# A change to a kernel

A Trainium2 kernel in raw Bass. Each change is traced through the code before it is run; then its result is given, and at the end why.

## The inputs

From the reference program:

~~~python
D_MODEL = 1024
BATCH = 1
SEQ = 512
DEPTH = 1
HEAD_DIM = 64
Q_BLOCK = 128
NSA_Q_HEADS = 8
NSA_KV_GROUPS = 2
NSA_HPG = NSA_Q_HEADS // NSA_KV_GROUPS
CMP_BLOCK = 32
CMP_STRIDE = 16
CMP_HIDDEN = 4 * HEAD_DIM
SLC_BLOCK = 64
N_SELECT = 16
N_LOCAL_FORCED = 2
WIN = 512
DIL_PATTERNS = ((128, 1), (512, 4), (2048, 16))
DIL_HPG = 4
DIL_HEADS = DIL_HPG * len(DIL_PATTERNS)
REL_BUCKETS = 32
REL_MAX_DIST = 2048
N_HEADS_TOTAL = NSA_Q_HEADS + DIL_HEADS
D_FF = 2816
EPS = 1e-6
NEG = -1e30
BIG = 1e30
NSA_Q_W = NSA_Q_HEADS * HEAD_DIM
NSA_KV_W = NSA_KV_GROUPS * HEAD_DIM
DIL_W = DIL_HEADS * HEAD_DIM
PROJ_WIDTHS = (NSA_Q_W, NSA_KV_W, NSA_KV_W, NSA_KV_W, NSA_KV_W, NSA_KV_W, NSA_KV_W,
               3 * NSA_Q_HEADS, DIL_W, DIL_W, DIL_W, D_MODEL, D_MODEL)
PROJ_WIDTH = sum(PROJ_WIDTHS)
BRANCH_A_W = NSA_Q_W
BRANCH_B_W = DIL_HPG * HEAD_DIM
kernel_name = "hybrid_nsa_dilated_macaron_block"
_drawn_inputs = setup_inputs
def setup_inputs(seed: int = 0) -> dict:
    key = jax.random.key(seed)
    ks = jax.random.split(key, 24)
    def w(k, shape, fan_in):
        return jax.random.normal(k, shape, jnp.float32) * fan_in ** -0.5
    def gain(k):
        return 1.0 + 0.05 * jax.random.normal(k, (DEPTH, D_MODEL), jnp.float32)
    L = DEPTH
    return {
        "x": jax.random.normal(ks[0], (BATCH, SEQ, D_MODEL), jnp.float32),
        "ffn1_norm_pre": gain(ks[1]),
        "ffn1_w_gu": w(ks[2], (L, D_MODEL, 2 * D_FF), D_MODEL),
        "ffn1_w_down": w(ks[3], (L, D_FF, D_MODEL), D_FF),
        "ffn1_norm_post": gain(ks[4]),
        "mix_norm_pre": gain(ks[5]),
        "w_in": w(ks[6], (L, D_MODEL, PROJ_WIDTH), D_MODEL),
        "cmp_pos_k": 0.1 * jax.random.normal(ks[7], (L, CMP_BLOCK, HEAD_DIM), jnp.float32),
        "cmp_w1_k": w(ks[8], (L, CMP_BLOCK * HEAD_DIM, CMP_HIDDEN), CMP_BLOCK * HEAD_DIM),
        "cmp_w2_k": w(ks[9], (L, CMP_HIDDEN, HEAD_DIM), CMP_HIDDEN),
        "cmp_pos_v": 0.1 * jax.random.normal(ks[10], (L, CMP_BLOCK, HEAD_DIM), jnp.float32),
        "cmp_w1_v": w(ks[11], (L, CMP_BLOCK * HEAD_DIM, CMP_HIDDEN), CMP_BLOCK * HEAD_DIM),
        "cmp_w2_v": w(ks[12], (L, CMP_HIDDEN, HEAD_DIM), CMP_HIDDEN),
        "w_branch_nsa": w(ks[13], (L, BRANCH_A_W, D_MODEL), BRANCH_A_W),
        "w_branch_dil": w(ks[14], (L, BRANCH_B_W, D_MODEL), BRANCH_B_W),
        "w_out": w(ks[15], (L, D_MODEL, D_MODEL), D_MODEL),
        "mix_norm_post": gain(ks[16]),
        "ffn2_norm_pre": gain(ks[17]),
        "ffn2_w_gu": w(ks[18], (L, D_MODEL, 2 * D_FF), D_MODEL),
        "ffn2_w_down": w(ks[19], (L, D_FF, D_MODEL), D_FF),
        "ffn2_norm_post": gain(ks[20]),
        "rel_bias": 0.1 * jax.random.normal(ks[21], (REL_BUCKETS, N_HEADS_TOTAL), jnp.float32),
    }
def setup_inputs(seed=0):
    import zlib
    import numpy as np
    out = dict(_drawn_inputs(seed))
    spreads = {}
    factors = {'cmp_pos_k': 5.941, 'ffn2_norm_post': 3.745}
    for name, (base, spread) in spreads.items():
        noise = np.random.default_rng([zlib.crc32(name.encode()), seed]).standard_normal(out[name].shape)
        drawn = base * np.exp(spread * noise) if base else spread * noise
        out[name] = __import__('jax').numpy.asarray(drawn.astype(out[name].dtype))
    for name, factor in factors.items():
        out[name] = (out[name] * factor).astype(out[name].dtype)
    return out
~~~

## The kernel

This version passes the check below. Parts that the changes do not touch are left out, as marked.

~~~python
import math
import concourse.bass as bass
import numpy as np
from concourse import mybir
F32 = mybir.dt.float32
F32R = mybir.dt.float32r
ALU = mybir.AluOpType
ACT = mybir.ActivationFunctionType
AX_X = mybir.AxisListType.X
P = 128
S, D, F = 512, 1024, 2816
NT = S // P
KD = D // P
KF = F // P
HD = 64
NSA_H, NSA_G, HPG = 8, 2, 4
DIL_H, SLOTS = 12, 4
CB, CS = 32, 16
NCMP = (S - CB) // CS + 1
CPAD = 32
BUCKETS, MAX_DIST = 32, 2048
EPS = 1e-6
SCALE = HD ** -0.5
MASKED = 1e30
BIGGEST = 3e38
QN = 0
KCMP, VCMP, KSLC, VSLC, KWIN, VWIN = (NSA_H * HD + i * NSA_G * HD for i in range(6))
GN = NSA_H * HD + 6 * NSA_G * HD
QD = GN + 3 * NSA_H
KDL = QD + DIL_H * HD
VDL = KDL + DIL_H * HD
GA = VDL + DIL_H * HD
GB = GA + D
DIL_KEYS = 2 * P
NSA_W = 640
CMP_W = 1024
D0_W = 384
D12_W = 256
NSA_AT, CMP_AT = 0, NSA_W
# ... lines 40 to 42 left out
TAB_W = D2_AT + D12_W
assert TAB_W == 5 * S
BIAS_PARTS = ((0, 1), (2, 3, 4))
BIAS_BANKS = (4, 5, 6, 4, 5)
CMP_ZERO = CB - 1 + CS * (CPAD - 1)
W = 2048
UP, DOWN = KF, KF // 2
FFN1 = 0
PROJ = FFN1 + UP + DOWN
NPROJ, NV, NCOMP = 10, 4, 4
MIX = PROJ + NPROJ
GATE = MIX + NV + NCOMP
NGATE = 8
BDIL = GATE + NGATE
BNSA = BDIL + 1
OUT = BNSA + 2
FFN2 = OUT + 4
STEPS = FFN2 + UP + DOWN
PAIR_PROJ = UP
PAIR_GATE = PAIR_PROJ + NV
PAIR_FFN2 = PAIR_GATE + NGATE
def bucket(d):
    d = np.maximum(d, 0)
    exact = BUCKETS // 2
    large = exact + (np.log(np.maximum(d, exact).astype(np.float32) / np.float32(exact))
                     / np.float32(math.log(MAX_DIST / exact)) * (BUCKETS - exact)).astype(np.int32)
    return np.where(d < exact, d, np.minimum(large, BUCKETS - 1))
# ... lines 70 to 103 left out
def place(row):
    kind, _, t, _ = row
    return (t // 2 * 2 if t % 2 else 4 + t // 2) + (kind == "w") * (1 if t % 2 else 2)
def layer_kernel(nc, x, g1_pre, w1_gu, w1_down, g1_post, gm_pre, w_in, pos_k, cw1_k, cw2_k,
                 pos_v, cw1_v, cw2_v, w_bn, w_bd, w_out, gm_post, g2_pre, w2_gu, w2_down, g2_post,
                 rel, onehot, out):
    DIL, CMP, NSA = units()
    NDU, NNU = len(DIL), len(NSA)
    N0 = NDU + NT
    K = 1024
    ARENA = 207 * K
    base = (nc.sbuf_base + 31) // 32 * 32
    nc.alloc_sbuf_tensor("arena", [P, ARENA], mybir.dt.uint8)
    def at(name, offset, shape, dt=F32):
        return nc.alloc_sbuf_tensor_at(name, [P] + shape, dt, offset=base + offset)
# ... lines 119 to 124 left out
    R = 96 * K
    Y = R + 88 * K
    SM = Y + 16 * K
# ... lines 128 to 146 left out
    v_all = at("v_all", R + 40 * K, [NT, D])
# ... lines 148 to 161 left out
    vb_lo = at("vb_lo", R + 76 * K, [16, 64], F32R)
    blk = at("blk", R + 80 * K, [16, 64])
    kb_hi = at("kb_hi", R + 84 * K, [16, 64], F32R)
    kb_lo = at("kb_lo", R + 88 * K, [16, 64], F32R)
    pair_k = at("pair_k", R + 92 * K, [NSA_G, S])
    pair_v = at("pair_v", R + 96 * K, [NSA_G, S])
    hid_row = at("hid_row", R + 80 * K, [2, 2, P])
    gates_row = at("gates_row", R + 96 * K, [S])
    vc_diag = at("vc_diag", R + 100 * K + 128, [NSA_G, HPG * HD])
    gates = at("gates", R + 102 * K + 128, [NT, NSA_H, 3])
    f_nsa = at("f_nsa", R + 102 * K + 512, [2, 8])
    f_c = at("f_c", R + 102 * K + 640, [NT, 8])
    nm_c = at("nm_c", R + 102 * K + 768, [2, 8])
# ... lines 175 to 189 left out
    o = [SM]
    def small(name, shape, dt=F32):
        t = at(name, o[0], shape, dt)
        o[0] += (4 * int(np.prod(shape)) + 31) // 32 * 32
        assert o[0] <= ARENA
        return t
    sq = small("sq", [S])
    acc = small("acc", [S])
    rb = at("rb", SM, [S])
# ... lines 199 to 201 left out
    ones = small("ones", [P])
# ... lines 203 to 205 left out
    rstd = small("rstd", [NT])
# ... lines 207 to 209 left out
    stat_d = small("stat_d", [16])
    c_p = small("c_p", [4, 2, SLOTS])
    c_n = small("c_n", [NT, 2, SLOTS])
    valid = small("valid", [1])
    warm = small("warm", [1])
    x_ss = small("x_ss", [NT])
    rstd_s = small("rstd_s", [4])
    kc_pad = small("kc_pad", [2 * NSA_G, CPAD])
    ps = nc.alloc_psum_tensor("ps", [P, 8, S], F32)
    vec_dram = nc.dram_tensor("bias_by_distance", [20, TAB_W], F32, kind="Internal").ap()
    rep_n = nc.dram_tensor("bias_rows_sparse", [P, NSA_H, NSA_W], F32, kind="Internal").ap()
    rep_d0 = nc.dram_tensor("bias_rows_dense", [P, SLOTS, D0_W], F32, kind="Internal").ap()
    rep_d1 = nc.dram_tensor("bias_rows_strided4", [P, SLOTS, D12_W], F32, kind="Internal").ap()
    rep_d2 = nc.dram_tensor("bias_rows_strided16", [P, SLOTS, D12_W], F32, kind="Internal").ap()
    rep_c = nc.dram_tensor("bias_rows_compressed", [CPAD, NSA_H, CMP_W], F32, kind="Internal").ap()
    st_dram = nc.dram_tensor("dilated_stats", [S, 16], F32, kind="Internal").ap()
    c_dram = nc.dram_tensor("dilated_weights", [S, 8], F32, kind="Internal").ap()
    sem = lambda name: nc.alloc_semaphore(name)
    raw_loaded = [sem("raw_loaded0"), sem("raw_loaded1")]
    hi_half, g1_loaded = sem("hi_half"), sem("g1_loaded")
    xfT_done, xf_copied, y_copied, o_ready = sem("xfT_done"), sem("xf_copied"), sem("y_copied"), sem("o_ready")
    g_scaled, up_scaled, x_summed = sem("g_scaled"), sem("up_scaled"), sem("x_summed")
# ... lines 232 to 236 left out
    xT_done = sem("xT_done")
    act_read, dve_read = sem("act_read"), sem("dve_read")
    h_ready, hhi_ready, hlo_ready = sem("h_ready"), sem("hhi_ready"), sem("hlo_ready")
    y_done, y_squared, y_summed = sem("y_done"), sem("y_squared"), sem("y_summed")
    ss_done, sd_ready, rstd_ready, rb_ready = sem("ss_done"), sem("sd_ready"), sem("rstd_ready"), sem("rb_ready")
    x_scaled, x_new, x_new_pool, x_squared = sem("x_scaled"), sem("x_new"), sem("x_new_pool"), sem("x_squared")
    xhi_ready, xlo_ready, gates_scaled, gn_scaled, rstd_s_done = (
        sem("xhi_ready"), sem("xlo_ready"), sem("gates_scaled"), sem("gn_scaled"), sem("rstd_s_done"))
    rstd_s_ready = sem("rstd_s_ready")
    oT_done, out_stored = sem("oT_done"), sem("out_stored")
    biases_loaded, bias_n_loaded, cmp_loaded = sem("biases_loaded"), sem("bias_n_loaded"), sem("cmp_loaded")
    wg_loaded, wg_hi_ready, wg_lo_ready = sem("wg_loaded"), sem("wg_hi_ready"), sem("wg_lo_ready")
    gn_done, gates_ready = sem("gn_done"), sem("gates_ready")
    pairs_loaded, blk_ready, bhi_ready, blo_ready = [sem("pair_k_loaded"), sem("pair_v_loaded")], sem("blk_ready"), sem("bhi_ready"), sem("blo_ready")
    hid_ready, c2_done, kc_ready = sem("hid_ready"), sem("c2_done"), sem("kc_ready")
    hidT_done, hidT_ready, g_row_ready, gT_done = sem("hidT_done"), sem("hidT_ready"), sem("g_row_ready"), sem("gT_done")
    s_done, s_biased, p_ready, pT_done, pT_ready, o_read = (
        sem("s_done"), sem("s_biased"), sem("p_ready"), sem("pT_done"), sem("pT_ready"), sem("o_read"))
    yc_ready = sem("yc_ready")
    stats_stored, stats_loaded, e_in, e_ready, c_ready, c_stored, c_loaded = (
        sem("stats_stored"), sem("stats_loaded"), sem("e_in"), sem("e_ready"), sem("c_ready"), sem("c_stored"), sem("c_loaded"))
    w2_loaded = sem("w2_loaded")
    cT_gains = sem("gains_transposed")
    gains_ready = sem("gains_ready")
    o_nsa_read = sem("o_nsa_read")
    pv_done = sem("pv_done")
    odil_scaled, ydT_done, yd_summed, ydhi_ready, ydlo_ready = (
        sem("odil_scaled"), sem("ydT_done"), sem("yd_summed"), sem("ydhi_ready"), sem("ydlo_ready"))
    y_nsa_ready, ynT_done, ynhi_ready, ynlo_ready = sem("y_nsa_ready"), sem("ynT_done"), sem("ynhi_ready"), sem("ynlo_ready")
# ... lines 266 to 271 left out
    MODES = ((0, 0), (0, 1), (1, 0))
# ... lines 273 to 275 left out
    def stat_dil(row):
        _, j, t, _ = row
        g, slot = j // SLOTS, j % SLOTS
        if g == 0:
            return st_0[:, t, 0, slot:slot + 1], st_0[:, t, 1, slot:slot + 1]
        return (st_p[:, t, 2 * (g - 1), slot:slot + 1], st_p[:, t, 2 * (g - 1) + 1, slot:slot + 1])
    def stat_nsa(turn):
        def of(row):
            i = 8 * (turn % 2) + place(row)
            return stat_m[:, i:i + 1], stat_d[:, i:i + 1]
        return of
    def stats_of(u):
        return stat_dil if u < NDU else stat_nsa((u - N0) // 5)
    def paired_views(dst, c):
        out = []
        for h in range(2):
            to = dst[:, c % 2, :].rearrange("p (k h g d) -> p k h g d", h=2, g=2, d=HD)[:, :, h]
            of = ring_raw[:, c % 2, :].rearrange("p (k g h d) -> p k g h d", h=2, g=2, d=HD)[:, :, :, h]
            out.append((to, of))
        return out
    def y_event(p, m):
        if p == 1:
            return (w_used, OUT + m // 2 + 1) if m % 2 else (y_done, KD - 1 + m // 2 + 1)
        first, end = (0, PROJ) if p == 0 else (KD - 1 + 4, STEPS)
        return (y_done, first + m + 1) if m < KD - 1 else (w_used, end)
    FIN = (((0, 4, 0), (1, 5, 0), (2, 6, 0)), ((3, 4, 1), (4, 5, 2)), ((5, 4, 4), (6, 5, 5), (7, 6, 5)))
    def xlo_event(r, m):
        return xlo_ready, KD * r + m + 1
    def x_event(r, m):
        if r in (1, 2):
            return x_new_pool, KD * (r - 1) + m + 1
        return x_new, m + 1
    def square_of(p, m):
        return acc if m == 0 else sq if m % 2 else sq_mix if p == 1 else sq_ffn
    def b_event(m):
        return (b_done, m + 1) if m < KD - 1 else (w_used, BDIL + 1)
    def a_event(m):
        return (a_done, m + 1 - m // 4) if m % 4 < 3 else (w_used, BNSA + m // 4 + 1)
    ALL = DIL + CMP + NSA
    NU = len(ALL)
    block = nc.Block()
    with block:
        @block.sync
        def _(sp):
            for t in range(NT):
                sp.dma_start(x_tok[:, t, :], x[t * P:t * P + P, :]).then_inc(x_loaded[t], 16)
            def load(i, c, first, second):
                if not (isinstance(i, int) and 2 * i + c < 2):
                    sp.wait_ge(lo_ready, 2 * i + (c - 1))
                for dst, src in (first, second):
                    sp.dma_start(dst, src).then_inc(raw_loaded[c % 2], 16)
            def view(c, inner):
                return ring_raw[:, c % 2, :].rearrange("p (k c) -> p k c", c=inner)
            def load_up(w_gu, base, i, u):
                v = view(base + u, 256)
                load(i, base + u,
                     (v[:, :, 0:P], by_k(w_gu[:, bass.ds(i * (2 * P) + u * P, P)])),
                     (v[:, :, P:256], by_k(w_gu[:, bass.ds(i * (2 * P) + (u * P + F), P)])))
            def load_down(w_down, base, i, u):
                v = view(base + u, D)
                load(i, base + u, (v[:, 0, :], w_down[bass.ds(i * (4 * P) + 2 * u * P, P), :]),
                     (v[:, 1, :], w_down[bass.ds(i * (4 * P) + (2 * u + 1) * P, P), :]))
            def load_cols(n, w, c0):
                v = view(n, 256)
                src = by_k(w[:, c0:c0 + 256])
                load(0, n, (v[:, 0:4, :], src[:, 0:4, :]), (v[:, 4:8, :], src[:, 4:8, :]))
            def load_two(n, w, c0, c1):
                v = view(n, 256)
                load(0, n, (v[:, :, 0:P], by_k(w[:, c0:c0 + P])), (v[:, :, P:256], by_k(w[:, c1:c1 + P])))
            def load_ffn(w_gu, w_down, base):
                for u in range(2):
                    load_up(w_gu, base, 0, u)
                with sp.Fori(1, UP // 2) as i:
                    for u in range(2):
                        load_up(w_gu, base, i, u)
                load_down(w_down, base + UP, 0, 0)
                with sp.Fori(0, (DOWN - 1) // 2) as i:
                    for u in range(1, 3):
                        load_down(w_down, base + UP, i, u)
# ... lines 355 to 358 left out
            load_two(PROJ + 3, w_in, KSLC, KWIN)
            for i in range(3):
                load_cols(PROJ + 4 + i, w_in, QD + 256 * i)
            for i in range(3):
                load_cols(PROJ + 7 + i, w_in, KDL + 256 * i)
            for i, w1 in enumerate((cw1_k, cw1_k, cw1_v, cw1_v)):
                if i == 0:
                    load_two(MIX, w_in, VSLC, VWIN)
                else:
                    load_cols(MIX + 2 * i, w_in, VDL + 256 * (i - 1))
                load_cols(MIX + 2 * i + 1, w1[(i % 2) * D:(i % 2) * D + D, :], 0)
            for i in range(NGATE):
                load_cols(GATE + i, w_in, GA + 256 * i)
            v = view(BDIL, D)
            load(0, BDIL, (v[:, 0, :], w_bd[0:P, :]), (v[:, 1, :], w_bd[P:2 * P, :]))
            for i in range(2):
# ... lines 375 to 385 left out
        def _(pool):
            pool.memset(ident[:, :], 0.0).then_inc(consts, 1)
            pool.memset(ones[:, :], 1.0).then_inc(consts, 1)
            pool.memset(eps[:, :], EPS).then_inc(consts, 1)
            pool.memset(valid[:, :], 1.0).then_inc(consts, 1)
# ... lines 391 to 397 left out
            def add_y(r):
                for m in range(KD):
                    pool.wait_ge(x_scaled, KD * (r - 1) + m + 1)
                    pool.tensor_tensor(xres[:, m, :], xres[:, m, :], ysb[:, m, :], ALU.add).then_inc(x_new_pool, 1)
            def sum_squares(r):
                for m in range(1, KD):
                    pool.wait_ge(x_squared, KD * (r - 1) + m + 1)
                    if m > 1:
                        pool.wait_ge(x_summed, (KD - 1) * (r - 1) + m - 1)
                    pool.tensor_tensor(acc[:, :], x_sq[:, 0, :] if m == 1 else acc[:, :], x_sq[:, m, :],
                                       ALU.add).then_inc(x_summed, 1)
# ... lines 409 to 418 left out
            def spread(rows, step, first, width):
                n, heads, w = rows.shape
                return bass.AP(tensor=rows.tensor, offset=first, ap=[[heads * w - step, n], [w, heads], [1, width]])
            add_y(1)
            sum_squares(1)
            pool.wait_ge(w_used, PROJ)
            pool.dma_start(wg_raw[:, :, :], by_k(w_in[:, GN:GN + 24])).then_inc(wg_loaded, 16)
            for dst, w2 in ((w2k[:, :, 0, :], cw2_k), (w2k[:, :, 1, :], cw2_k), (w2v[:, :, :], cw2_v)):
                pool.dma_start(dst, w2.rearrange("(c p) d -> p c d", p=P)).then_inc(w2_loaded, 16)
# ... lines 428 to 430 left out
            for g in range(NSA_G):
                for h in range(HPG):
                    src = bass.AP(tensor=rep_c.tensor, offset=(g * HPG + h) * CMP_W + CMP_ZERO - (CB - 1),
                                  ap=[[NSA_H * CMP_W - CS, CPAD], [1, S]])
                    pool.dma_start(bias_cT[h * CPAD:(h + 1) * CPAD, g, :], src).then_inc(cmp_loaded, 16)
            pool.wait_ge(dve_read, 3)
            for i, pair in enumerate((pair_k, pair_v)):
                for g in range(NSA_G):
                    src = kv4[g * HD:g * HD + HD, i, :]
                    pool.dma_start(pair[0:HD, g, :], src).then_inc(pairs_loaded[i], 16)
                    pool.dma_start(pair[HD:P, g, 0:S - 1], src[:, 1:S]).then_inc(pairs_loaded[i], 16)
            pool.wait_ge(s_done, NDU)
            pool.dma_start(bias_n[:, :, :], spread(rep_n, 1, P - 1, S)).then_inc(bias_n_loaded, 16)
            pool.wait_ge(p_ready, NDU)
            pool.dma_start(st_dram.rearrange("(l r) c -> l (r c)", r=4),
                           st_p[:, :, :, :].rearrange("p a b c -> p (a b c)")).then_inc(stats_stored, 16)
            pool.wait_ge(stats_stored, 16)
            pool.dma_start(st_n[:, :, :, :].rearrange("p t a b -> p t (a b)"),
# ... lines 449 to 457 left out
            for g in range(3):
                for r in range(4):
                    c = e_n[:, 0, r, :] if g == 0 else c_p[:, r, g - 1, :]
                    pool.tensor_tensor(o_dil[:, g, r, :, :], o_dil[:, g, r, :, :],
                                       c.unsqueeze(2).broadcast_to([P, SLOTS, HD]), ALU.mult).then_inc(odil_scaled, 1)
            add_y(2)
            sum_squares(2)
        @block.scalar
        def _(act):
            def hi(i, c, paired=False):
                act.wait_ge(raw_loaded[c % 2], 32 * i + 32 * (c // 2 + 1))
                if not (isinstance(i, int) and 2 * i + c < 2):
                    act.wait_ge(w_used, 2 * i + (c - 1))
                for dst, src in paired_views(ring_hi, c) if paired else [(ring_hi[:, c % 2, :], ring_raw[:, c % 2, :])]:
                    e = act.activation(dst, src, ACT.Copy)
                e.then_inc(hi_ready, 1)
            def hi_halves(n):
                act.wait_ge(raw_loaded[n % 2], 32 * (n // 2 + 1))
                act.wait_ge(w_used, n - 1)
                for half, done in ((slice(0, W // 2), hi_half), (slice(W // 2, W), hi_ready)):
                    act.activation(ring_hi[:, n % 2, half], ring_raw[:, n % 2, half], ACT.Copy).then_inc(done, 1)
            def root(i):
                act.wait_ge(ss_done, i)
                act.activation(sd[:, :], ps[:, 7 if i == 5 else 4 if i % 2 else 6, 0:S:P], ACT.Sqrt, scale=1.0 / D,
                               bias=eps[:, :]).then_inc(sd_ready, 1)
            def warm_root():
                act.wait_ge(consts, 6)
                act.activation(warm[:, :], eps[:, :], ACT.Sqrt, scale=1.0 / D, bias=eps[:, :])
            def round_x(r, g, chunks=range(KD)):
                for m in chunks:
                    act.wait_ge(*x_event(r, m))
                    act.activation(xn_hi[:, m, :], xres[:, m, :], ACT.Copy, scale=gains[:, g, m:m + 1]).then_inc(xhi_ready, 1)
                    if r:
                        act.activation(x_sq[:, m, :], xres[:, m, :], ACT.Square).then_inc(x_squared, 1)
            def take_y(p, m):
                if m == 0:
                    warm_root()
                act.wait_ge(*y_event(p, m))
                if m >= 3:
                    act.wait_ge(y_summed, (KD - 2) * p + m - 2)
                act.activation(square_of(p, m)[:, :], ps[:, m, :], ACT.Square).then_inc(y_squared, 1)
                if p == 2:
                    act.activation(y_gained[:, m, :], ps[:, m, :], ACT.Copy, scale=gains[:, 5, m:m + 1]).then_inc(y_copied, 1)
                else:
                    act.activation(ysb[:, m, :], ps[:, m, :], ACT.Copy)
            def copy_x(part):
                for j, bank, copies in FIN[part]:
                    act.wait_ge(xfT_done, j + 1)
                    act.activation(x_fin[j // NT][:, j % NT, :], ps[:, bank, :], ACT.Copy).then_inc(xf_copied, 1)
            def ffn(base, pair0, h0, p):
                def up(i, u):
                    act.wait_ge(g_scaled, 2 * i + (h0 + u + 1))
                    act.activation(silu_g[:, u, :], silu_g[:, u, :], ACT.Silu).then_inc(act_read, 1)
                    if p == 2 and isinstance(i, int) and u == 1:
                        copy_x(2)
                    if not (isinstance(i, int) and 2 * i + u == 0):
                        hi(i, base + u + 2)
                    act.wait_ge(h_ready, 2 * i + (h0 + u + 1))
                    act.activation(hT_hi[:, bass.ds(i * (2 * S) + u * S, S)], h_f32[:, u, :], ACT.Copy).then_inc(hhi_ready, 1)
                if p:
                    copy_x(0)
# ... lines 519 to 522 left out
                for u in range(2):
                    up(0, u)
                    for c in BIAS_PARTS[u] if p == 0 else ():
                        act.wait_ge(vec_mm, c + 1)
                        act.activation(bias_vec[0:20, c * S:c * S + S], ps[0:20, BIAS_BANKS[c], :], ACT.Copy,
                                       scale=-1.0).then_inc(vec_copied, 1)
                with act.Fori(1, UP // 2) as i:
                    for u in range(2):
# ... lines 531 to 555 left out
            act.wait_ge(x_sums, NT)
            act.activation(sd[:, :], x_ss[:, :], ACT.Sqrt, scale=1.0 / D, bias=eps[:, :]).then_inc(sd_ready, 1)
            hi(0, 1)
            ffn(FFN1, 0, 0, 0)
# ... lines 560 to 563 left out
            for i in range(NPROJ):
# ... lines 565 to 567 left out
                if i == 1:
                    act.wait_ge(wg_loaded, 16)
                    act.activation(wg_hi[:, :, :], wg_raw[:, :, :], ACT.Copy).then_inc(wg_hi_ready, 1)
                if i in (6, 8):
                    act.wait_ge(blk_ready, 2 if i == 6 else 4)
                    act.activation((kb_hi if i == 6 else vb_hi)[:, :, :], blk[:, :, :], ACT.Copy).then_inc(bhi_ready, 1)
            for i in range(NV):
                n = MIX + 2 * i
                act.wait_ge(w_used, n + 1)
                hi_halves(n + 2)
                if i == 2:
                    act.wait_ge(rstd_s_ready, 1)
                for t in range(2):
                    e = act.activation(v_all[:, t, 256 * i:256 * i + 256], ps[:, 2 * ((MIX + i) % 2), t * 256:t * 256 + 256],
                                       ACT.Copy, scale=(rstd if i < 2 else rstd_s)[:, t:t + 1])
                e.then_inc(act_read, 1)
                act.wait_ge(w_used, n + 2)
                hi_halves(n + 3)
                if i % 2:
                    act.activation(hid_row[0:64, i // 2, :, :].rearrange("p c j -> p (c j)"), ps[0:64, 4 + i // 2, 0:256],
                                   ACT.Silu).then_inc(hid_ready, 1)
            def exps(u):
# ... lines 590 to 594 left out
                if NDU <= u < N0:
                    act.activation(p_sb[:, u % 2, 0:256], s_sb[:, u % 2, 0:256], ACT.Exp, scale=-1.0).then_inc(p_ready, 1)
                    return
                c0 = 0
# ... lines 599 to 605 left out
            def take_o(u):
                act.wait_ge(pv_done, u + 1)
                _, j, r0, _ = ALL[u][0]
                rows = len(ALL[u])
                act.activation(o_dil[:, j // SLOTS, r0:r0 + rows, j % SLOTS, :],
                               heads2(ps[:, 5 + u % 2, 0:HD * rows]), ACT.Copy).then_inc(o_read, 1)
            for u in range(NU):
                exps(u)
                if u == 5:
                    act.wait_ge(gn_scaled, 1)
                    act.activation(gates_row[0:24, :], gates_row[0:24, :], ACT.Sigmoid).then_inc(g_row_ready, 1)
                if 3 <= u < NDU + 3:
                    take_o(u - 3)
                if u == N0 + 8:
                    act.wait_ge(e_in, 1)
                    act.activation(e_n[:, :, :, :], e_n[:, :, :, :], ACT.Exp, scale=-1.0).then_inc(e_ready, 1)
            act.wait_ge(y_nsa_ready, 1)
            for i in range(NGATE):
                n = GATE + i
                act.wait_ge(gates_scaled, i + 1)
                both = sig[:, 2 * i:2 * i + 2, :].rearrange("p a b -> p (a b)")
                act.activation(both, both, ACT.Sigmoid).then_inc(act_read, 1)
                hi(0, n + 2)
                if i == 4:
                    for c in range(2):
                        act.wait_ge(yd_summed, 3 * (c + 1))
                        act.activation(yd_hi[:, c, :], yd[:, c, :], ACT.Copy).then_inc(ydhi_ready, 1)
                if i == 6:
                    for c in range(4):
                        act.wait_ge(ynT_done, c + 1)
                        act.activation(yn_hi[:, c, :], ps[:, 4 + c, :], ACT.Copy).then_inc(ynhi_ready, 1)
            hi(0, BDIL + 2)
            for i in range(2):
                for m in range(4 * i, 4 * i + 4):
                    act.wait_ge(merged, m + 1)
                    act.activation(xn_hi[:, m, :], mrg[:, m % 2, 1, :], ACT.Copy).then_inc(mhi_ready, 1)
                hi(0, BNSA + i + 2)
            for i in range(4):
# ... lines 644 to 652 left out
        def _(dve):
            chained = [0]
            def chain(instruction):
                chained[0] += 1
                instruction.then_inc(dve_chain, 1)
                dve.wait_ge(dve_chain, chained[0])
            def lo(i, c, paired=False):
                dve.wait_ge(hi_ready, 2 * i + (c + 1))
                whole = [(ring_lo[:, c % 2, :], ring_raw[:, c % 2, :])]
                rounded = [ring_hi[:, c % 2, :]]
                if paired:
                    whole, rounded = paired_views(ring_lo, c), [dst for dst, _ in paired_views(ring_hi, c)]
                for (dst, src), r in zip(whole, rounded):
                    e = dve.tensor_tensor(dst, src, f32(r), ALU.subtract)
                e.then_inc(lo_ready, 1)
            def lo_halves(n, count):
                for half, ready, at in ((slice(0, W // 2), hi_half, count), (slice(W // 2, W), hi_ready, n + 1)):
                    dve.wait_ge(ready, at)
                    e = dve.tensor_tensor(ring_lo[:, n % 2, half], ring_raw[:, n % 2, half], f32(ring_hi[:, n % 2, half]), ALU.subtract)
                e.then_inc(lo_ready, 1)
            def invert(i):
                dve.wait_ge(sd_ready, i + 1)
                dve.reciprocal(rstd[:, :], sd[:, :]).then_inc(rstd_ready, 1)
                dve.wait_ge(rb_ready, i + 1)
            def lo_x(r, g, m):
                dve.wait_ge(xhi_ready, KD * r + m + 1)
                dve.scalar_tensor_tensor(out=xn_lo[:, m, :], in0=xres[:, m, :], scalar=gains[:, g, m:m + 1],
                                         in1=f32(xn_hi[:, m, :]), op0=ALU.mult, op1=ALU.subtract).then_inc(xlo_ready, 1)
            def sum_y(p, m):
                dve.wait_ge(y_squared, KD * p + m + 1)
                if m >= 2:
                    dve.wait_ge(y_summed, (KD - 2) * p + m - 1)
                dve.tensor_tensor(acc[:, :], acc[:, :], square_of(p, m)[:, :], ALU.add).then_inc(y_summed, 1)
            def add_y(p, g, then):
                invert(2 * p + 1)
                for m in range(KD + 1):
                    if m < KD:
                        dve.scalar_tensor_tensor(out=ysb[:, m, :], in0=ysb[:, m, :], scalar=gains[:, g, m:m + 1],
                                                 in1=ps[:, 5, :], op0=ALU.mult, op1=ALU.mult).then_inc(x_scaled, 1)
                    if m >= 2:
                        then(m - 2)
                then(KD - 1)
# ... lines 695 to 752 left out
            dve.wait_ge(sd_ready, 1)
            dve.reciprocal(rstd[:, :], sd[:, :]).then_inc(rstd_ready, 1)
            dve.wait_ge(cT_gains, 2)
            chain(dve.tensor_copy(gains[:, 1:6, :].rearrange("p a b -> p (a b)"), ps[:, 6, KD:6 * KD]))
# ... lines 757 to 767 left out
            chain(dve.tensor_copy(rb[:, :], ps[:, 7, :]))
            def take(dst, n, scale, strided):
                for c in range(2):
                    to, of, by = dst[:, c, :], ps[:, 2 * (n % 2) + c, :], rb[:, :]
                    if strided:
                        to = to.rearrange("p (r l) -> p l r", r=4)
                        of, by = of.rearrange("p (l r) -> p l r", r=4), by.rearrange("p (l r) -> p l r", r=4)
                    e = dve.scalar_tensor_tensor(out=to, in0=of, scalar=scale, in1=by, op0=ALU.mult, op1=ALU.mult)
                e.then_inc(dve_read, 1)
            def blocks(i, pair):
                dve.wait_ge(pairs_loaded[i], 64)
# ... lines 779 to 810 left out
                    b_hi, b_lo = (kb_hi, kb_lo) if i == 6 else (vb_hi, vb_lo)
                    dve.wait_ge(bhi_ready, (i - 4) // 2)
                    dve.tensor_tensor(b_lo[:, :, :], blk[:, :, :], f32(b_hi[:, :, :]), ALU.subtract).then_inc(blo_ready, 1)
            for i in range(NV):
                n = MIX + 2 * i
                dve.wait_ge(w_used, n + 1)
                if i == 0:
                    dve.wait_ge(rstd_s_done, 1)
                    dve.tensor_copy(rstd_s[:, :], ps[:, 6, 0:4]).then_inc(rstd_s_ready, 1)
                if i == 2:
                    dve.wait_ge(rstd_s_ready, 1)
                for t in (2, 3):
                    e = dve.tensor_scalar(v_all[:, t, 256 * i:256 * i + 256], ps[:, 2 * ((MIX + i) % 2) + 1, (t - 2) * 256:(t - 1) * 256],
                                          (rstd if i < 2 else rstd_s)[:, t:t + 1], None, ALU.mult)
                e.then_inc(dve_read, 1)
                lo_halves(n + 2, 2 * i + 1)
                lo_halves(n + 3, 2 * i + 2)
            dve.wait_ge(hidT_done, 1)
            dve.tensor_copy(hid_k[:, :, :].rearrange("p c n -> p (c n)"), ps[:, 6, 0:P])
            for g in range(NSA_G):
# ... lines 831 to 837 left out
                dve.tensor_copy(kc_pad[rows, g, :], ps[rows, 5, g * CPAD:g * CPAD + CPAD])
            for h in range(HPG):
                rows = slice(h * CPAD, (h + 1) * CPAD)
                e = dve.tensor_copy(vc_diag[rows, :, h * HD:h * HD + HD], heads2(ps[rows, 5, P:2 * P]))
            e.then_inc(kc_ready, 1)
            dve.wait_ge(gn_done, 1)
            dve.tensor_tensor(gates_row[0:24, :], ps[0:24, 7, :], rb[0:24, :], ALU.mult).then_inc(gn_scaled, 1)
            def bias_of(row):
                kind, h, t, keys = row
                if kind == "d0":
                    return bias_d0[:, h, DIL_KEYS - P * len(keys):DIL_KEYS]
                if kind == "d12":
                    return bias_d12[:, h - SLOTS, :]
                return bias_n[:, h, S - P * len(keys):S]
# ... lines 852 to 872 left out
            def take_pT(u):
                dve.wait_ge(pT_done, u + 1)
                if u >= 2:
                    dve.wait_ge(pv_done, u - 1)
                w = P * sum(len(row[3]) for row in ALL[u])
                dve.tensor_copy(pT_sb[:, u % 2, 0:w], ps[:, 3 + u % 2, 0:w]).then_inc(pT_ready, 1)
# ... lines 879 to 881 left out
            def cmp_sums(t):
                u = NDU + t
                dve.wait_ge(p_ready, u + 1)
                chain(dve.tensor_reduce(den_c[:, :], by_head(p_sb[:, u % 2, 0:256]), AX_X, ALU.add))
            def cmp_factors(t):
                chain(dve.reciprocal(den_c[:, :], den_c[:, :]))
                chain(dve.tensor_tensor(f_c[:, t, :], den_c[:, :], gates[:, t, :, 0], ALU.mult))
                if t == 0:
                    chain(dve.tensor_scalar(f_c[:, t, :], f_c[:, t, :], valid[:, :], None, ALU.mult))
            def cmp_out(t):
                dve.wait_ge(pv_done, NDU + t + 1)
                dve.tensor_tensor(y_nsa[:, t, :, :], heads2(ps[:, 7 - t % 2, :]), spread_head(f_c[:, t, :], HD),
                                  ALU.mult).then_inc(yc_ready, 1)
            def take_head(turn):
                h = turn // 2 + HPG * (turn % 2)
# ... lines 897 to 916 left out
            def dil_weights():
                dve.wait_ge(stats_loaded, 16)
                st = lambda g, k: st_0[:, :, k, :] if g == 0 else st_n[:, :, 2 * (g - 1) + k, :]
                chain(dve.tensor_tensor(w_n[:, :, :], st(0, 0), st(1, 0), ALU.min))
                chain(dve.tensor_tensor(w_n[:, :, :], w_n[:, :, :], st(2, 0), ALU.min))
                for g in range(3):
                    e = dve.tensor_tensor(e_n[:, g, :, :], st(g, 0), w_n[:, :, :], ALU.subtract)
                e.then_inc(e_in, 1)
            def dil_norm():
                st = lambda g, k: st_0[:, :, k, :] if g == 0 else st_n[:, :, 2 * (g - 1) + k, :]
                dve.wait_ge(e_ready, 1)
                chain(dve.tensor_tensor(w_n[:, :, :], e_n[:, 0, :, :], st(0, 1), ALU.mult))
                for g in (1, 2):
                    chain(dve.tensor_tensor(st(g, 1), e_n[:, g, :, :], st(g, 1), ALU.mult))
                    chain(dve.tensor_tensor(w_n[:, :, :], w_n[:, :, :], st(g, 1), ALU.add))
                chain(dve.reciprocal(w_n[:, :, :], w_n[:, :, :]))
                for g in (1, 2):
                    dve.tensor_tensor(c_n[:, :, g - 1, :], e_n[:, g, :, :], w_n[:, :, :], ALU.mult)
                dve.tensor_tensor(e_n[:, 0, :, :], e_n[:, 0, :, :], w_n[:, :, :], ALU.mult).then_inc(c_ready, 1)
# ... lines 936 to 1030 left out
        def _(pe):
            def part(kind, slot, k0, width):
                return ring[kind][:, slot, k0:k0 + width]
            def cols_step(slot, norm=None, between={}):
                for k in range(KD):
                    if k in between:
                        between[k]()
                    if norm is not None:
                        pe.wait_ge(*xlo_event(norm, k))
                    for c in range(2):
                        for i, (a, b) in enumerate(MODES):
                            e = pe.matmul(ps[:, 2 * slot + c, :], part(a, slot, k * 256 + c * P, P), xn[b][:, k, :],
                                          start=(k == 0 and i == 0), stop=(k == KD - 1 and i == 2))
                e.then_inc(w_used, 1)
            def keep_warm(n, bank):
                for _ in range(n):
                    pe.matmul(ps[:, bank, 0:P], ident[:, :], ident[:, :], start=True, stop=True)
            def column_sums(bank, src, first, last):
                for t in range(NT):
                    e = pe.matmul(ps[:, bank, t * P:t * P + P], src[:, t * P:t * P + P], ones[:, :],
                                  start=(first and t == 0), stop=last, skip_group_check=True)
                return e
            def spread_rstd(i, bank, warm):
                keep_warm(warm, 6 if i == 0 else 3)
                pe.wait_ge(rstd_ready, i + 1)
                for t in range(NT):
                    e = pe.matmul(ps[:, bank, t * P:t * P + P], rstd[:, t:t + 1].broadcast_to([P, P]), ident[:, :],
                                  start=True, stop=True)
                e.then_inc(rb_ready, 1)
            def transpose_gains():
                pe.wait_ge(gains_loaded, 112)
                pe.transpose(ps[:, 6, 0:80], gains_row[0:80, :], ident[0:80, 0:80]).then_inc(cT_gains, 1)
            def x_by_token(part):
                for j, bank, copies in FIN[part]:
                    if copies:
                        pe.wait_ge(xf_copied, copies)
                    for c in range(4):
                        e = pe.transpose(ps[:, bank, c * P:c * P + P],
                                         xres[:, j // NT * 4 + c, j % NT * P:j % NT * P + P], ident[:, :])
                    e.then_inc(xfT_done, 1)
            def sum_x(r):
                pe.wait_ge(x_summed, (KD - 1) * r)
                if r == 2:
                    pe.wait_ge(xf_copied, 3)
                column_sums(6, acc[:, :], True, True).then_inc(ss_done, 1)
            def sum_squares(p, bank):
                pe.wait_ge(y_summed, (KD - 2) * (p + 1))
                column_sums(bank, acc[:, :], True, False)
                pe.wait_ge(y_squared, KD * (p + 1))
                column_sums(bank, square_of(p, KD - 1)[:, :], False, True).then_inc(ss_done, 1)
            def norm_y(p):
                sum_squares(p, 4)
                spread_rstd(2 * p + 1, 5, 3)
                keep_warm(8, 3)
            def ffn(base, pair0, h0, p, norm):
                def up(i, u):
                    pe.wait_ge(lo_ready, 2 * i + (base + u + 1))
                    if not (isinstance(i, int) and 2 * i + u < 2):
                        pe.wait_ge(up_scaled, 2 * i + (h0 + u - 1))
                    first = isinstance(i, int) and i == 0
                    cols_step((base + u) % 2, norm if first and u == 0 else None,
                              {3: lambda: x_by_token(1), 4: lambda: sum_x(2), 6: lambda: spread_rstd(4, 7, 0)} if first and u == 1 and p else
                              {4: transpose_gains, 7: lambda: spread_rstd(0, 7, 0)} if first and u == 0 and not p else {})
# ... lines 1094 to 1108 left out
                for u in range(2):
# ... lines 1110 to 1112 left out
                    if p == 0:
                        pe.wait_ge(small_loaded, 32)
                        pe.wait_ge(tab_ready, 1)
                        for c in BIAS_PARTS[u]:
                            if c >= 3:
                                pe.wait_ge(vec_copied, c - 2)
                            pe.matmul(ps[0:20, BIAS_BANKS[c], :], tab[0:BUCKETS + 1, :], onehot_sb[0:BUCKETS + 1, c * S:c * S + S],
                                      start=True, stop=True).then_inc(vec_mm, 1)
                with pe.Fori(1, UP // 2) as i:
                    for u in range(2):
# ... lines 1123 to 1151 left out
            def proj(i, u):
                pe.wait_ge(lo_ready, 2 * i + (PROJ + u + 1))
                first = isinstance(i, int) and i == 0
                if not first:
                    pe.wait_ge(dve_read, 2 * i + (u - 1))
                cols_step((PROJ + u) % 2, 1 if first and u == 0 else None,
                          {4: lambda: sum_x(1), 6: lambda: spread_rstd(2, 7, 0)} if first and u else {})
# ... lines 1159 to 1170 left out
                for l in range(8):
                    for q, (a, b) in enumerate(MODES):
                        e = pe.matmul(ps[0:64, 4 + kv, 0:256], blocks[b][:, 8 * (i % 2) + l, :], part(a, n % 2, l * 256, 256),
                                      start=(i % 2 == 0 and l == 0 and q == 0), stop=(i % 2 == 1 and l == 7 and q == 2),
                                      skip_group_check=True)
                e.then_inc(w_used, 1)
            for r in range(4):
                e = pe.matmul(ps[:, 6, r:r + 1], rb[0:1, r:S:4], ones[0:1, 0:1], start=True, stop=True)
            e.then_inc(rstd_s_done, 1)
            for i in range(NV):
                n = MIX + 2 * i
                pair = 2 * ((MIX + i) % 2)
                pe.wait_ge(lo_ready, n + 1)
                pe.wait_ge(act_read, PAIR_PROJ + i - 1)
                pe.wait_ge(dve_read, NPROJ + i - 1)
                for t in range(NT):
                    tokens = slice(t * P, t * P + P) if i < 2 else slice(t, S, 4)
                    for k in range(KD):
                        for q, (a, b) in enumerate(MODES):
                            e = pe.matmul(ps[:, pair + t // 2, (t % 2) * 256:(t % 2) * 256 + 256],
                                          xn[b][:, k, tokens], part(a, n % 2, k * 256, 256),
                                          start=(k == 0 and q == 0), stop=(k == KD - 1 and q == 2))
                e.then_inc(w_used, 1)
# ... lines 1194 to 1218 left out
            def widen(row):
                kind, h, t, _ = row
                if (kind, t) == ("w", 0) or h == DIL_H - 1:
                    return 0, 0
                return (HD, 0) if (kind, t) == ("w", 2) else (0, HD)
# ... lines 1224 to 1261 left out
            def transposes(u):
                pe.wait_ge(p_ready, u + 1)
                if u >= 2:
                    pe.wait_ge(pT_ready, u - 1)
                n = sum(len(row[3]) for row in ALL[u])
                for x in range(n):
                    e = pe.transpose(ps[:, 3 + u % 2, x * P:x * P + P], p_sb[:, u % 2, x * P:x * P + P], ident[:, :])
                e.then_inc(pT_done, 1)
            def values(u):
# ... lines 1271 to 1294 left out
                e.then_inc(pv_done, 1)
            pe.wait_ge(dve_read, NPROJ + NV)
            pe.wait_ge(act_read, PAIR_GATE)
            for i in range(NU + 3):
                if i == 8:
# ... lines 1300 to 1307 left out
                if i < NU:
                    scores(i)
                if 2 <= i < NU + 2:
                    transposes(i - 2)
                u = i - 3
                if u >= 0:
                    if 2 <= u < NDU:
                        pe.wait_ge(o_read, u - 1)
                    if u == N0 + 5:
                        pe.wait_ge(yc_ready, NT)
                    if u >= N0 + 10 and (u - N0) % 5 == 0:
                        pe.wait_ge(o_nsa_read, (u - N0) // 5 - 1)
                    values(u)
            pe.wait_ge(s_biased, NU)
            pe.wait_ge(pT_ready, NU)
            def gate_pair(i):
                for u in range(2):
                    pe.wait_ge(lo_ready, 2 * i + (GATE + u + 1))
                    pe.wait_ge(act_read, 2 * i + (PAIR_GATE + u - 1))
                    cols_step((GATE + u) % 2)
            with pe.Fori(0, 2) as i:
# ... lines 1329 to 1353 left out
            for m in range(KD):
# ... lines 1355 to 1360 left out
                e.then_inc(b_done if m < KD - 1 else w_used, 1)
            pe.wait_ge(act_read, PAIR_FFN2)
            for m in range(KD):
                n = BNSA + m // 4
# ... lines 1365 to 1390 left out
            def y_by_token(j):
                for c in range(4):
                    e = pe.transpose(ps[:, j, c * P:c * P + P], y_gained[:, j // NT * 4 + c, j % NT * P:j % NT * P + P], ident[:, :])
                e.then_inc(oT_done, 1)
# ... lines 1395 to 1403 left out
INPUTS = ["x", "ffn1_norm_pre", "ffn1_w_gu", "ffn1_w_down", "ffn1_norm_post", "mix_norm_pre", "w_in",
# ... lines 1405 to 1407 left out
def kernel(**inputs):
# ... lines 1409 to 1418 left out
    for name, a in arrays.items():
        args.append(nc.dram_tensor(name, a.shape, mybir.dt.from_np(a.dtype), kind="ExternalInput").ap())
    args.append(nc.dram_tensor("out", (S, D), F32, kind="ExternalOutput").ap())
# ... lines 1422 to 1425 left out
~~~

## The check

Each version is built for the chip and then run in the instruction-level simulator with its race detector on. The run must end, and the outputs must be finite and agree with the reference within bounds. A version can fail by a data race, a semaphore race, a deadlock, NaN or inf, wrong values, a read of memory that it has not written, or a refusal by the build. The simulator fills memory that was never written with NaN and refuses most reads of bytes that still belong to an earlier tile.

## Change 1, to the kernel above

~~~diff
--- before.py
+++ after.py
@@ -165,6 +165,7 @@
     kb_lo = at("kb_lo", R + 88 * K, [16, 64], F32R)
     pair_k = at("pair_k", R + 92 * K, [NSA_G, S])
     pair_v = at("pair_v", R + 96 * K, [NSA_G, S])
+    v_nat = at("v_nat", R + 92 * K, [NT, 2 * 256])
     hid_row = at("hid_row", R + 80 * K, [2, 2, P])
     gates_row = at("gates_row", R + 96 * K, [S])
     vc_diag = at("vc_diag", R + 100 * K + 128, [NSA_G, HPG * HD])
@@ -213,7 +214,6 @@
     valid = small("valid", [1])
     warm = small("warm", [1])
     x_ss = small("x_ss", [NT])
-    rstd_s = small("rstd_s", [4])
     kc_pad = small("kc_pad", [2 * NSA_G, CPAD])
     ps = nc.alloc_psum_tensor("ps", [P, 8, S], F32)
     vec_dram = nc.dram_tensor("bias_by_distance", [20, TAB_W], F32, kind="Internal").ap()
@@ -222,6 +222,7 @@
     rep_d1 = nc.dram_tensor("bias_rows_strided4", [P, SLOTS, D12_W], F32, kind="Internal").ap()
     rep_d2 = nc.dram_tensor("bias_rows_strided16", [P, SLOTS, D12_W], F32, kind="Internal").ap()
     rep_c = nc.dram_tensor("bias_rows_compressed", [CPAD, NSA_H, CMP_W], F32, kind="Internal").ap()
+    v_dram = nc.dram_tensor("strided_values", [S, 2 * 256], F32, kind="Internal").ap()
     st_dram = nc.dram_tensor("dilated_stats", [S, 16], F32, kind="Internal").ap()
     c_dram = nc.dram_tensor("dilated_weights", [S, 8], F32, kind="Internal").ap()
     sem = lambda name: nc.alloc_semaphore(name)
@@ -240,9 +241,8 @@
     y_done, y_squared, y_summed = sem("y_done"), sem("y_squared"), sem("y_summed")
     ss_done, sd_ready, rstd_ready, rb_ready = sem("ss_done"), sem("sd_ready"), sem("rstd_ready"), sem("rb_ready")
     x_scaled, x_new, x_new_pool, x_squared = sem("x_scaled"), sem("x_new"), sem("x_new_pool"), sem("x_squared")
-    xhi_ready, xlo_ready, gates_scaled, gn_scaled, rstd_s_done = (
-        sem("xhi_ready"), sem("xlo_ready"), sem("gates_scaled"), sem("gn_scaled"), sem("rstd_s_done"))
-    rstd_s_ready = sem("rstd_s_ready")
+    xhi_ready, xlo_ready, gates_scaled, gn_scaled = (
+        sem("xhi_ready"), sem("xlo_ready"), sem("gates_scaled"), sem("gn_scaled"))
     oT_done, out_stored = sem("oT_done"), sem("out_stored")
     biases_loaded, bias_n_loaded, cmp_loaded = sem("biases_loaded"), sem("bias_n_loaded"), sem("cmp_loaded")
     wg_loaded, wg_hi_ready, wg_lo_ready = sem("wg_loaded"), sem("wg_hi_ready"), sem("wg_lo_ready")
@@ -256,6 +256,7 @@
     stats_stored, stats_loaded, e_in, e_ready, c_ready, c_stored, c_loaded = (
         sem("stats_stored"), sem("stats_loaded"), sem("e_in"), sem("e_ready"), sem("c_ready"), sem("c_stored"), sem("c_loaded"))
     w2_loaded = sem("w2_loaded")
+    v_stored, v_loaded = sem("v_stored"), sem("v_loaded")
     cT_gains = sem("gains_transposed")
     gains_ready = sem("gains_ready")
     o_nsa_read = sem("o_nsa_read")
@@ -293,6 +294,8 @@
             of = ring_raw[:, c % 2, :].rearrange("p (k g h d) -> p k g h d", h=2, g=2, d=HD)[:, :, :, h]
             out.append((to, of))
         return out
+    def v_of(i, t):
+        return v_nat[:, t, 256 * i:256 * i + 256] if i < 2 else v_all[:, t, 256 * (i - 2):256 * (i - 1)]
     def y_event(p, m):
         if p == 1:
             return (w_used, OUT + m // 2 + 1) if m % 2 else (y_done, KD - 1 + m // 2 + 1)
@@ -362,10 +365,10 @@
             for i in range(3):
                 load_cols(PROJ + 7 + i, w_in, KDL + 256 * i)
             for i, w1 in enumerate((cw1_k, cw1_k, cw1_v, cw1_v)):
-                if i == 0:
-                    load_two(MIX, w_in, VSLC, VWIN)
+                if i == 2:
+                    load_two(MIX + 2 * i, w_in, VSLC, VWIN)
                 else:
-                    load_cols(MIX + 2 * i, w_in, VDL + 256 * (i - 1))
+                    load_cols(MIX + 2 * i, w_in, VDL + (256 * (i + 1) if i < 2 else 0))
                 load_cols(MIX + 2 * i + 1, w1[(i % 2) * D:(i % 2) * D + D, :], 0)
             for i in range(NGATE):
                 load_cols(GATE + i, w_in, GA + 256 * i)
@@ -439,6 +442,11 @@
                     src = kv4[g * HD:g * HD + HD, i, :]
                     pool.dma_start(pair[0:HD, g, :], src).then_inc(pairs_loaded[i], 16)
                     pool.dma_start(pair[HD:P, g, 0:S - 1], src[:, 1:S]).then_inc(pairs_loaded[i], 16)
+            pool.wait_ge(act_read, PAIR_PROJ + 2)
+            pool.wait_ge(dve_read, NPROJ + 2)
+            pool.dma_start(v_dram.rearrange("(t p) c -> p t c", p=P), v_nat[:, :, :]).then_inc(v_stored, 16)
+            pool.wait_ge(v_stored, 16)
+            pool.dma_start(v_all[:, :, 512:1024], v_dram.rearrange("(l r) c -> l r c", r=4)).then_inc(v_loaded, 16)
             pool.wait_ge(s_done, NDU)
             pool.dma_start(bias_n[:, :, :], spread(rep_n, 1, P - 1, S)).then_inc(bias_n_loaded, 16)
             pool.wait_ge(p_ready, NDU)
@@ -575,11 +583,9 @@
                 n = MIX + 2 * i
                 act.wait_ge(w_used, n + 1)
                 hi_halves(n + 2)
-                if i == 2:
-                    act.wait_ge(rstd_s_ready, 1)
                 for t in range(2):
-                    e = act.activation(v_all[:, t, 256 * i:256 * i + 256], ps[:, 2 * ((MIX + i) % 2), t * 256:t * 256 + 256],
-                                       ACT.Copy, scale=(rstd if i < 2 else rstd_s)[:, t:t + 1])
+                    e = act.activation(v_of(i, t), ps[:, 2 * ((MIX + i) % 2), t * 256:t * 256 + 256],
+                                       ACT.Copy, scale=rstd[:, t:t + 1])
                 e.then_inc(act_read, 1)
                 act.wait_ge(w_used, n + 2)
                 hi_halves(n + 3)
@@ -814,14 +820,9 @@
             for i in range(NV):
                 n = MIX + 2 * i
                 dve.wait_ge(w_used, n + 1)
-                if i == 0:
-                    dve.wait_ge(rstd_s_done, 1)
-                    dve.tensor_copy(rstd_s[:, :], ps[:, 6, 0:4]).then_inc(rstd_s_ready, 1)
-                if i == 2:
-                    dve.wait_ge(rstd_s_ready, 1)
                 for t in (2, 3):
-                    e = dve.tensor_scalar(v_all[:, t, 256 * i:256 * i + 256], ps[:, 2 * ((MIX + i) % 2) + 1, (t - 2) * 256:(t - 1) * 256],
-                                          (rstd if i < 2 else rstd_s)[:, t:t + 1], None, ALU.mult)
+                    e = dve.tensor_scalar(v_of(i, t), ps[:, 2 * ((MIX + i) % 2) + 1, (t - 2) * 256:(t - 1) * 256],
+                                          rstd[:, t:t + 1], None, ALU.mult)
                 e.then_inc(dve_read, 1)
                 lo_halves(n + 2, 2 * i + 1)
                 lo_halves(n + 3, 2 * i + 2)
@@ -1174,9 +1175,6 @@
                                       start=(i % 2 == 0 and l == 0 and q == 0), stop=(i % 2 == 1 and l == 7 and q == 2),
                                       skip_group_check=True)
                 e.then_inc(w_used, 1)
-            for r in range(4):
-                e = pe.matmul(ps[:, 6, r:r + 1], rb[0:1, r:S:4], ones[0:1, 0:1], start=True, stop=True)
-            e.then_inc(rstd_s_done, 1)
             for i in range(NV):
                 n = MIX + 2 * i
                 pair = 2 * ((MIX + i) % 2)
@@ -1184,7 +1182,7 @@
                 pe.wait_ge(act_read, PAIR_PROJ + i - 1)
                 pe.wait_ge(dve_read, NPROJ + i - 1)
                 for t in range(NT):
-                    tokens = slice(t * P, t * P + P) if i < 2 else slice(t, S, 4)
+                    tokens = slice(t * P, t * P + P)
                     for k in range(KD):
                         for q, (a, b) in enumerate(MODES):
                             e = pe.matmul(ps[:, pair + t // 2, (t % 2) * 256:(t % 2) * 256 + 256],
@@ -1311,6 +1309,8 @@
                     transposes(i - 2)
                 u = i - 3
                 if u >= 0:
+                    if u == 2 * SLOTS:
+                        pe.wait_ge(v_loaded, 16)
                     if 2 <= u < NDU:
                         pe.wait_ge(o_read, u - 1)
                     if u == N0 + 5:
~~~

### Trace

1. Hunks in order.
- `v_nat` is added at R+92K, shape [NT, 512] in fp32. The `rstd_s` buffer goes.
- `v_dram` [512, 512] is added in DRAM.
- `rstd_s_done` and `rstd_s_ready` go; `v_stored` and `v_loaded` come.
- `v_of(i, t)` sends i = 0, 1 to `v_nat` and i = 2, 3 to `v_all` columns 0:512.
- The sync queue changes which weight columns land in the V steps.
- Pool gets two waits, a store `v_nat` to `v_dram`, a wait, and a load into `v_all[:, :, 512:1024]`.
- ACT and DVE drop the `rstd_s` waits and copy, and write `v_of(i, t)` scaled by `rstd`.
- PE drops four small matmuls into bank 6 and takes contiguous tokens for every i.
- PE waits for `v_loaded` at `u == 2 * SLOTS`, which is u = 8.

2. Do the columns still arrive where they belong?
Before, i = 0 gave VSLC/VWIN in 0:256, i = 1 gave VDL in 256:512, i = 2 gave VDL+256 in 512:768, and i = 3 gave VDL+512 in 768:1024.
Now `VDL + (256 * (i + 1) if i < 2 else 0)` gives VDL+256 for i = 0 and VDL+512 for i = 1. They fill `v_nat` 0:256 and 256:512, and then `v_all` 512:1024.
For i = 2, `load_two` fills `v_all` 0:256; for i = 3, VDL+0 fills 256:512. The final columns match.

3. Do the tokens match?
Before, tile t of the strided part held token 4p + t on partition p, from `slice(t, S, 4)`.
Now `"(t p) c -> p t c"` stores `v_nat[p, t]` to row 128t + p, the natural token. The load `"(l r) c -> l r c"` puts row 4l + r at `v_all[l, r]`.
Example: partition 5, r = 2 receives row 22, and the old code had 4·5 + 2 = 22. The scale is per token in natural order, so `rstd[:, t:t + 1]` is the right one, and `rstd_s` has no printed reader left.

4. Are the new DMAs legal?
The SBUF sides keep partitions in dim 0 with 128 partitions. The inner runs are 512 fp32, or 2 KiB. The dtypes are equal on both sides. The second DMA reads DRAM that the first one wrote, and `pool.wait_ge(v_stored, 16)` stands between them; the Trainium skill's page on DMA bandwidth and descriptors names that full count of 16 as the proof of landing. This closes.

5. When does Pool start the store?
`act_read` reaches PAIR_PROJ + 2 after the ACT writes of i = 1, since PE's own wait `act_read, PAIR_PROJ + i - 1` fixes the base. `dve_read` reaches NPROJ + 2 after the DVE writes of i = 1.
All eight tile pieces of `v_nat` are therefore written: ACT writes t = 0, 1 and DVE writes t = 2, 3, for i = 0, 1. No unwritten bytes are stored.

6. Which bytes does `v_nat` share?
Its size is 4·512·4 = 8192 bytes, so it spans R+92K to R+100K. Tile t lies at R+92K + 2K·t.
`kb_lo` spans R+88K to R+92K and ends where it begins. `vc_diag` begins at R+100K+128, past it.
`pair_k` spans R+92K to R+96K and lies under t = 0, 1. `pair_v` spans R+96K to R+100K and lies under t = 2, 3. `gates_row` [S] spans R+96K to R+98K and lies exactly under t = 2, on partitions 0 to 23.

7. Do the first `v_nat` writes collide with the pair buffers?
The pair DMAs end in `pairs_loaded[i]`, and DVE's `blocks` opens with `dve.wait_ge(pairs_loaded[i], 64)`. ACT waits for `blk_ready` 4 at i = 8 of the projections, before its V loop. The body of `blocks` is left out, but its counts 2 and 4 fit two increments for each pair. DVE itself ran `blocks` earlier in its own stream, and before its V loop, at i = 8 of the projections, it waits for `bhi_ready` 2, which ACT gives only after `blk_ready` 4. Nothing printed shows a fault here.

8. Can the store still be reading when `gates_row` is written?
The write is `dve.tensor_tensor(gates_row[0:24, :], ps[0:24, 7, :], rb[0:24, :], ALU.mult).then_inc(gn_scaled, 1)`. Its explicit predecessor is `dve.wait_ge(gn_done, 1)`, together with DVE's earlier stream: the four V trips, `hidT_done`, and the compressed key copies.
The store's completion shows in `v_stored` alone. That is a new name, waited for only by Pool. What passes it onward is `v_loaded`, whose only waiter is PE at u = 8, plus Pool's later increments such as `bias_n_loaded`, which follow `s_done` NDU.

9. Could `gn_done` be behind one of those signals?
PE's increment of `gn_done` is among left-out lines. PE's `v_loaded` wait sits in loop trip i = 11, ahead of values(8). ACT needs `gn_scaled` at u = 5 of its exps, and take_pT on DVE for the early units follows the `gates_row` write in DVE's stream.
PE's transposes(2) wait for `pT_ready` 1, which DVE gives only after that write, and this comes at trip i = 4. So `gn_done` must have fired before trip 4, ahead of the `v_loaded` wait at trip 11. No path leads from store completion to the DVE write.

10. Could the direction be the other way, write before store?
No. Pool waits only for `dve_read` NPROJ + 2, and DVE goes on to NPROJ + 4 and past it. The store's read of `v_nat[0:24, 2, :]` and the DVE write of the same bytes are unordered. By usual speed the store would be finished, since two more V trips lie between, but no semaphore says so. ACT's in-place Sigmoid on `gates_row` has the same exposure.

11. What of `v_all`?
The load writes columns 512:1024 while ACT and DVE write 0:512 for i = 2, 3; each tile row splits at byte 2048, so the bytes are disjoint. The earlier occupants of R+40K to R+56K are not printed. The strided readers begin after the wait at u = 8, if the first eight units are the dense ones (4 tiles × 4 slots, two rows each); `units` and `values` are left out.

12. Does the added wait block the machine?
Pool needs V trips 0 and 1, which need no later Pool work in the printed code. PE reaches u = 8 with the load already issued or coming. Pool's next wait, `s_done` NDU, comes after that issue. No cycle is visible.

13. Do the removed matmuls carry an order away?
Bank 6 columns 0:4 lose a PE write and a DVE read. The bank's next printed reader, `ps[:, 6, 0:P]`, waits for `hidT_done`. This closes.

14. Weighing.
Values, tokens, legality and waiting cycles come out right. The one fault is the DMA read of `v_nat` tile 2 against the DVE write of `gates_row` over R+96K to R+98K, with no ordering on any schedule. The forecast is a data race reported at that pair; the remaining doubt is whether the detector counts an unordered pair that is far apart in time.

Verdict before the run: it fails with a data race (chance of passing: 20 in 100).

### Result

The version failed with a data race.

~~~text
RaceCondition: Single-core race (core 0)
WRITE(gates_row_98) without proper synchronization with prior op READ(v_nat_96) that updates v_stored to 16, but this WRITE only waited on v_stored >= 0. The prior op is SDMA packets on SWDGE queue 0 (qPoolDynamic) engines 0,1,2,3,4,5,6,7,8,9,10,11,12,13,14,15 (#31 on engine 0).
Prior Instruction I-522 :  PL DMACopy wait:S[dve_read]>=12 out=[dt.float32@strided_values_set:[[512, 128], [65536, 4], [1, 512]]] in=[dt.float32@v_nat_96_set:[[2048, 128], [512, 4], [1, 512]]] queue=qPoolDynamic mode=Copy oob_is_err=True cce_op=AluOpType.bypass single_packet=False ant_dge_precooked=False  update:S[v_stored]+=16
Current Instruction I-1778 : DVE TensorTensor wait:S[gn_done]>=1 out=[dt.float32@gates_row_98_set:[[512, 24], [1, 512]]] in=[dt.float32@ps_set+3584:[[4096, 24], [1, 512]], dt.float32@rb_121_set:[[512, 24], [1, 512]]] op=AluOpType.mult  update:S[gn_scaled]++1
~~~

## Trying a fix

Steps 8 and 10 found it: I-522, the store from `v_nat_96`, is unordered with I-1778, which writes `gates_row_98` after waiting on `v_stored >= 0`. DVE needs `v_stored` 16; waiting right after its V loop also covers its later writes there.

~~~diff
--- before.py
+++ after.py
@@ -827,4 +827,5 @@
                 lo_halves(n + 2, 2 * i + 1)
                 lo_halves(n + 3, 2 * i + 2)
+            dve.wait_ge(v_stored, 16)
             dve.wait_ge(hidT_done, 1)
             dve.tensor_copy(hid_k[:, :, :].rearrange("p c n -> p (c n)"), ps[:, 6, 0:P])
~~~

The full count of 16 on `v_stored` precedes the `gates_row` write in DVE's stream, and ACT's Sigmoid inherits the order through `gn_scaled`. Pool's store needs only V trips 0 and 1, so the new wait closes no cycle. The remaining risk is an unprinted occupant of `v_nat` or of `v_all` columns 512:1024, or a strided unit that starts before u = 8. A pass is likely. Chance of passing: 83 in 100.

The patched version failed with a data race.

~~~text
RaceCondition: Single-core race (core 0)
READ(v_all_75) without proper synchronization with prior op WRITE(v_all_75) that updates v_loaded to 16, but this READ only waited on v_loaded >= 0. The prior op is SDMA packets on SWDGE queue 0 (qPoolDynamic) engines 0,1,2,3,4,5,6,7,8,9,10,11,12,13,14,15 (#32 on engine 0).
Prior Instruction I-524 :  PL DMACopy wait:S[v_stored]>=16 out=[dt.float32@v_all_75_set+512:[[4096, 128], [1024, 4], [1, 512]]] in=[dt.float32@strided_values_set:[[512, 512], [1, 1], [1, 512]]] queue=qPoolDynamic mode=Copy oob_is_err=True cce_op=AluOpType.bypass single_packet=False ant_dge_precooked=False  update:S[v_loaded]+=16
[cut]
~~~

### A second try, on top of the first

The first fault is gone: the store and `gates_row` are no longer named, and another race shows. I-524, the load into `v_all` columns 512:1024, is unordered with a READ that waited on `v_loaded >= 0`; the reader's line is cut. It is likely a values matmul before u = 8. Dense slot j starts at column 256 + 64j, so j = 3 ends at 512. `widen` returns `(0, HD)` for dilated heads other than `DIL_H - 1`; if values applies it, as is likely, j = 3 reads 448:576, crossing into the load. The change's `if u == 2 * SLOTS:` is too late. PE needs the full 16 before any value read that touches the loaded columns. One wait ahead of the unit loop serves whatever the order of units, and makes the late one redundant.

~~~diff
--- before.py
+++ after.py
@@ -1295,4 +1295,5 @@
             pe.wait_ge(dve_read, NPROJ + NV)
             pe.wait_ge(act_read, PAIR_GATE)
+            pe.wait_ge(v_loaded, 16)
             for i in range(NU + 3):
                 if i == 8:
@@ -1311,6 +1312,4 @@
                 u = i - 3
                 if u >= 0:
-                    if u == 2 * SLOTS:
-                        pe.wait_ge(v_loaded, 16)
                     if 2 <= u < NDU:
                         pe.wait_ge(o_read, u - 1)
~~~

Every matmul of the unit loop now follows the completed load, so a widened or early strided read is ordered. Pool's store and load need only V trips 0 and 1 and its own earlier work, none of it behind this loop in the printed code, so no deadlock is expected. What remains is a reader of `v_all` outside the loop or a later hidden overlap; both look unlikely, and a pass is expected. Chance of passing: 88 in 100.

The patched version passed the check.

The pass bears out both waits together; neither was run alone in a passing version, and nothing was run on a chip. Strided V still goes through DRAM. The PE wait cures the read but orders more than needed: scores and early units no longer overlap the load. If dense units run two per head, a wait at `u == 6` would serve. The DVE wait could stand just before the `gates_row` write, if nothing that DVE writes before it, `hid_k` included, lies in the bytes of `v_nat`; its place is left out. The reader's line is cut from the second message, so which matmul it is, and that it is widened, is inferred and rests on the left-out `units` and `values`.

## Why change 1 failed

Two rules decide it. An engine may write a tensor laid over bytes that an earlier DMA reads only when the write is ordered after that DMA's completion, for example by its own engine's wait for the full count or through another engine that has waited. A read of loaded bytes needs the same order, widened operands included. The first message shows the first rule; the Trainium skill's DMA page gives the ground for both, the full count of the completion semaphore.

Before the change, `pair_v` was the printed tenant under `gates_row`, and `dve.wait_ge(pairs_loaded[i], 64)` covered its loads. All of `v_all` was written by ACT and DVE, and PE's waits for `act_read` PAIR_GATE and `dve_read` NPROJ + NV ahead of the unit loop covered every column. Columns 512:1024 now come from Pool's DMA, outside both counts.

A chip has no such order either. A late store would carry gate values into the strided V (not run).

The trace in hindsight. Steps 6, 8, 9 and 10 decided the first fault and hold. Step 11 is likely incomplete where it says "The strided readers begin after the wait at u = 8": the columns are also read by a unit that is not strided. With `widen` giving `(0, HD)`, dense head 3 would read them from u = 6, if the dense units run two per head; `units` and `values` are left out. Step 14's "The one fault" is false: with the first fault mended, the run showed a second race, on `v_all`, and the patched version passed only with an earlier wait for the load. The result settles step 14's doubt: the checker does count an unordered pair far apart in the program.

To carry over. When a new buffer is laid over an arena that later tenants reuse, list every tenant of those bytes and check that each later write is ordered after the new DMA's completion, directly or through another engine's wait. When a wait is placed before the first reader of loaded columns, include operands that a helper widens into the neighbouring columns.
